# A change to a kernel

A Trainium2 kernel in raw Bass. Each change is traced through the code before it is run; then its result is given, and at the end why.

## The inputs

From the reference program:

~~~python
D_MODEL = 1024
BATCH = 1
SEQ = 256
DEPTH = 2
MEM_LEN = 256
EPS = 1e-6
D_FF = 2816
CONV_WIDTH = 3
CONV_CH = D_MODEL // 2
SWA_HEADS = 8
SWA_KV_HEADS = 2
SWA_HEAD_DIM = 64
WINDOW = 128
MOBA_HEADS = 8
MOBA_KV_HEADS = 4
MOBA_HEAD_DIM = D_MODEL // MOBA_HEADS
MOBA_BLOCK = 256
MOBA_TOPK = 3
MOBA_Q_CHUNK = 16
REL_BUCKETS = 32
REL_MAX_DIST = 128
REL_HEADS = SWA_HEADS
XA_HEADS = 4
XA_HEAD_DIM = 128
XA_W = XA_HEADS * XA_HEAD_DIM
N_EVEN = (DEPTH + 1) // 2
N_ODD = DEPTH // 2
SWA_Q_W = SWA_HEADS * SWA_HEAD_DIM
SWA_KV_W = SWA_KV_HEADS * SWA_HEAD_DIM
EVEN_IN = 3 * CONV_CH + SWA_Q_W + 2 * SWA_KV_W
EVEN_MIX = CONV_CH + SWA_Q_W
MOBA_Q_W = MOBA_HEADS * MOBA_HEAD_DIM
MOBA_KV_W = MOBA_KV_HEADS * MOBA_HEAD_DIM
ODD_IN = MOBA_Q_W + 2 * MOBA_KV_W
DEPTH_2 = 1
CHUNK = 64
D_PLE = 256
D_CONV = 512
CONV_WIDTH_2 = 31
N_HEADS_GLA = 4
D_GLA_K = 256
D_GLA_V = 512
HEAD_K = D_GLA_K // N_HEADS_GLA
HEAD_V = D_GLA_V // N_HEADS_GLA
GATE_RANK = 16
GATE_TAU = 16.0
def setup_inputs(seed=0):
    out = dict(first_inputs(seed))
    for name, value in second_inputs(seed + 1).items():
        if name != "x":
            out[name + "_2"] = value
    return out
def setup_inputs(seed=0):
    import zlib
    import numpy as np
    out = dict(_drawn_inputs(seed))
    spreads = {}
    factors = {'ffn1_norm': 3.516,
     'ev_sinks': 4.247,
     'xa_norm': 8.0,
     'mem_norm': 8.0,
     'ffn2_norm': 5.214,
     'conv_b_2': 3.878,
     'conv_ln_g_2': 3.096,
     'conv_ln_b_2': 8.0,
     'gate_b_2': 3.905,
     'gla_norm_2': 3.432,
     'ffn2_norm_2': 3.567,
     'ple_norm_2': 7.155}
    for name, (base, spread) in spreads.items():
        noise = np.random.default_rng([zlib.crc32(name.encode()), seed]).standard_normal(out[name].shape)
        drawn = base * np.exp(spread * noise) if base else spread * noise
        out[name] = __import__('jax').numpy.asarray(drawn.astype(out[name].dtype))
    for name, factor in factors.items():
        out[name] = (out[name] * factor).astype(out[name].dtype)
    return out
~~~

## The kernel

This version passes the check below. Parts that the changes do not touch are left out, as marked.

~~~python
from contextlib import ExitStack
import numpy as np
import concourse.bass as bass
from concourse import mybir
P = 128
T = 256
NT = T // P
D = 1024
KD = D // P
FF = 2816
UC = 256
NJ = FF // UC
# ... lines 13 to 29 left out
ROWS, COLS, PAIRED, RANK, WIDE = "rows", "cols", "paired", "rank", "wide"
GATE_RANK = 16
CONV_TAPS = 31
CONV_GROUP = 32
CONV_STRIPS = P // CONV_GROUP
CONV_STEPS = 8
# ... lines 36 to 44 left out
ACT = mybir.ActivationFunctionType
AX = mybir.AxisListType
VECTORS, COL_OF, _at = [], {}, 0
for _input, _name, _n in (("ffn1_norm", "ffn1", 16), ("mem_norm", "mem", 8), ("mix_norm", "mix", 16),
# ... lines 49 to 62 stand in the diff
    large = 16 + (np.log(nf / np.float32(16)) / np.float32(np.log(8.0)) * np.float32(16)).astype(np.int32)
    b = np.where(d < 16, d, np.minimum(large, 31))
    return [int(np.argmax(b == n)) for n in range(32)] + [256]
def rows_of_vector(ap):
# ... lines 67 to 72 left out
    def next(self, name, n=1):
        self.seen[name] += n
        self.eng.wait_ge(self.sems[name], self.seen[name])
    def skip(self, name, n):
        self.seen[name] += n
def build(nc, a, out):
    units = []
    def col_unit(w, c0):
        units.append((COLS, w.rearrange("(k p) f -> p k f", p=P)[:, :, c0:c0 + UC]))
# ... lines 82 to 86 left out
    def ffn_units(gate, up, down):
        col_unit(gate, 0)
        col_unit(up, 0)
        for j in range(1, NJ):
            col_unit(gate, j * UC)
            col_unit(up, j * UC)
# ... lines 93 to 98 left out
    def cols_of(w, c0, n):
        for c in range(c0, c0 + n, UC):
            col_unit(w, c)
# ... lines 102 to 104 left out
    for l in range(2):
        ffn(a["ffn1_w_gate"][l], a["ffn1_w_up"][l], a["ffn1_w_down"][l])
        if l == 0:
# ... lines 108 to 111 left out
            for c in (512, 1024, 2048):
                col_unit(w, c)
            for c in (768, 1280, 0, 256):
                col_unit(w, c)
# ... lines 116 to 133 left out
    for c in (1024, 1280, 0, 512, 256, 768):
        col_unit(w, c)
    wide_units(w, 1536)
    for c in (2048, 2304):
        col_unit(w, c)
# ... lines 139 to 153 left out
    with ExitStack() as ctx:
        def sb(name, shape, dt=F32):
            return ctx.enter_context(nc.sbuf_tensor(name, shape, dt))
        raw = sb("raw", [P, RAW, 2 * HALF])
        w_hi = sb("w_hi", [P, SPL, HALF], F32R)
        w_lo = sb("w_lo", [P, SPL, HALF], F32R)
        x = sb("x", [P, NT, D])
        xT = sb("xT", [P, KD, 2, T], F32R)
        xT_hi, xT_lo = xT[:, :, 0, :], xT[:, :, 1, :]
        yT_hi = sb("yT_hi", [P, KD, T], F32R)
        yT_lo = sb("yT_lo", [P, KD, T], F32R)
        memT_hi = sb("memT_hi", [P, KD, T], F32R)
        memT_lo = sb("memT_lo", [P, KD, T], F32R)
        hid_hi = sb("hid_hi", [P, 4, T], F32R)
        hid_lo = sb("hid_lo", [P, 4, T], F32R)
# ... lines 169 to 175 stand in the diff
        diag = sb("diag", [P, NT, P])
        scale_row = sb("scale_row", [P, T])
        small = sb("small", [P, 256])
        rank_w = sb("rank_w", [P, T])
        rank_x = sb("rank_x", [P, T])
        table = sb("table", [8, 32])
        spread = sb("spread", [8, 384])
        bank = ctx.enter_context(nc.psum_tensor("bank", [P, 8, 512], F32))
        mean_sq, rstd = small[:, 0:2], small[:, 2:4]
        both_gains = small[:, 212:220]
# ... lines 186 to 197 left out
        mem_in = arena[:, 8192:10240].rearrange("p (t d) -> p t d", t=NT)
        junk = arena[:, 0:1024]
        result = arena[:, 0:2048].rearrange("p (t d) -> p t d", t=NT)
# ... lines 201 to 206 left out
        q_sb = arena[:, 6144:8192].rearrange("p (h t) -> p h t", t=T)
        k_sb = arena[:, 8192:9216].rearrange("p (h t) -> p h t", t=T)
        v_sb = arena[:, 9216:10240].rearrange("p (t d) -> p t d", t=NT)
# ... lines 210 to 215 stand in the diff
        conv_v = arena[:, 9472:9988].rearrange("p (n c) -> p n c", n=2)
        conv_b = arena[:, 10240:11264].rearrange("p (n c) -> p n c", n=2)
        conv_y = arena[:, 11264:12288].rearrange("p (n c) -> p n c", n=2)
        PAD = CONV_TAPS - 1
        glu = arena[:, 0:4 * GLU_WIDTH].rearrange("p (n c) -> p n c", n=4)
        conv_acc = arena[:, 1152:2176].rearrange("p (n c) -> p n c", n=4)
# ... lines 222 to 224 left out
        g_v = arena[:, 4224:5248].rearrange("p (t d) -> p t d", t=NT)
        g_r = arena[:, 5248:6272].rearrange("p (t d) -> p t d", t=NT)
# ... lines 227 to 232 left out
        ones = arena[:, 11904:12032]
# ... lines 234 to 239 left out
        o_nat = arena[:, 9344:10368].rearrange("p (t d) -> p t d", t=NT)
        p_in = arena[:, 6144:6656].rearrange("p (t c) -> p t c", t=NT)
        squares = arena[:, 7168:9216].rearrange("p (t d) -> p t d", t=NT)
        ple_gate = arena[:, 9216:11264].rearrange("p (t d) -> p t d", t=NT)
# ... lines 244 to 251 left out
        names = """vectors_loaded first_gains_loaded first_gains_psum x_loaded x1_loaded first_part_loaded second_part_loaded first_hi_ready first_lo_ready mem_loaded table_loaded sinks_loaded gain_loaded rank_loaded
            p_loaded gla_gain_loaded spread_stored spread_shifted bias_loaded out_stored
            pool_const spread_ready bias_masked gla_const rank_zero rows_zero tap_diags
            vectors_psum cols_ready
# ... lines 256 to 262 stand in the diff
        sem = {n: ctx.enter_context(nc.semaphore(n)) for n in names}
        raw_ready = [ctx.enter_context(nc.semaphore(f"raw_ready{i}")) for i in range(RAW)]
        block = ctx.enter_context(nc.Block())
        def d_bank(t, n):
# ... lines 267 to 290 left out
        def _(sp):
# ... lines 292 to 324 left out
            while u < len(units):
                if done < len(ffns) and u == ffns[done][0]:
# ... lines 327 to 333 left out
                    if u == 0:
# ... lines 335 to 337 left out
                        sp.dma_start(gain_row[:, :], a["final_norm"].rearrange("(a n) -> a n", a=1).to_broadcast([P, D]))\
                            .then_inc(sem["gain_loaded"], 16)
# ... lines 340 to 363 left out
        def _(pool):
            pool.memset(ident[:, :], 0.0).then_inc(sem["pool_const"], 1)
# ... lines 366 to 371 left out
            pool.wait_ge(sem["half_done"], 10)
# ... lines 373 to 389 left out
            for r in range(CONV_STRIPS):
                taps = a["conv_w_2"][0, r * CONV_STEPS:min((r + 1) * CONV_STEPS, CONV_TAPS), :]
                n = taps.shape[0] * (4 * P // CONV_GROUP)
                pool.dma_start(col_rows[0:n, 1, r * CONV_GROUP:(r + 1) * CONV_GROUP],
                               taps.rearrange("j (s c) -> (j s) c", c=CONV_GROUP)).then_inc(sem["vectors_loaded"], 16)
# ... lines 395 to 404 left out
            for n, m in enumerate((conv_c[:, 0, :], conv_u, conv_c[:, 1, :], conv_u, conv_b[:, 0, :], conv_b[:, 1, :])):
                pool.wait_ge(sem["nat_sb"], (1, 2, 4, 5, 6, 7)[n])
# ... lines 407 to 409 left out
            pool.wait_ge(sem["max_ready"], 6)
            pool.dma_start(bias[:, :, :], by_distance).then_inc(sem["bias_loaded"], 16)
            pool.wait_ge(sem["half_done"], 2 * ffns[3][0] + 16)
# ... lines 413 to 441 left out
            for n in range(2):
                pool.wait_ge(sem["nat_sb"], NAT_BEFORE_2 + 1 + 2 * n)
# ... lines 444 to 467 left out
        def _(act):
            c = Counter(act, sem)
            v_next = [0]
            def split(i=None, v=None):
                v = v_next[0] if v is None else v
                if v >= n_half:
                    return
                slot = (v // 2) % RAW
                if v % 2 == 0:
                    need = landed[v // 2]
                    act.wait_ge(raw_ready[slot], need if i is None else need + 16 * LOOP_HALVES // 2 // RAW * i)
                if v >= SPL:
                    need = v - SPL + 1
                    act.wait_ge(sem["half_done"], need if i is None else need + LOOP_HALVES * i)
                src, hi, _ = raw_half(v)
                act.activation(hi, src, ACT.Copy).then_inc(sem["hi_ready"], 1)
                if i is None:
                    v_next[0] += 1
            def splits(n):
                for _ in range(n):
                    split()
# ... lines 489 to 516 left out
            def ffn_step(f, j, i=None, after_sums=None, after_hidden=None):
# ... lines 518 to 522 left out
                def gate_low():
                    act.wait_ge(sem["half_done"], plus(g_half + 2, LOOP_HALVES))
                    act.activation(gate_part[:, :, :], bank[:, 0:2, T:2 * T], ACT.Copy).then_inc(sem["gate_part_ready"], 1)
                def up_low():
                    act.wait_ge(sem["half_done"], plus(g_half + 4, LOOP_HALVES))
                    act.activation(up_part[:, :, :], bank[:, 2:4, T:2 * T], ACT.Copy).then_inc(sem["up_part_ready"], 1)
# ... lines 529 to 551 left out
                act.activation(hid_hi[:, 2 * jb:2 * jb + 2, :], hidden[:, jb, :].rearrange("p (s t) -> p s t", s=2),
                               ACT.Copy).then_inc(sem["hidden_hi_ready"], 1)
# ... lines 554 to 596 left out
            def evac(n, dst, b, func=ACT.Copy, src=None):
                act.wait_ge(sem["half_done"], n)
                src = bank[:, b, :] if src is None else src
                act.activation(dst, src, func).then_inc(sem["nat_sb"], 1)
            def evac_nat(n, dst, b, func=ACT.Copy):
                act.wait_ge(sem["half_done"], n)
                for t in range(NT):
                    last = act.activation(dst[:, t, :], halves(bank[:, b, :])[:, t, :], func, scale=rstd[:, t:t + 1])
                last.then_inc(sem["nat_sb"], 1)
            def evac_rows(n, dst, b, scaled=True):
                for t in range(NT):
                    if t == 0:
                        c.next("first_rows")
                    else:
                        act.wait_ge(sem["half_done"], n)
                    act.activation(dst[:, t, :], bank[:, b + t, :], ACT.Copy, scale=rstd[:, t:t + 1] if scaled else 1.0)\
                        .then_inc(sem["nat_sb"], 1)
            def halves(m):
                return m.rearrange("p (s t) -> p s t", s=2)
            def evac_q(n, b):
                act.wait_ge(sem["half_done"], n)
                act.activation(q_sb[:, 2 * b:2 * b + 2, :], halves(bank[:, b, :]), ACT.Copy).then_inc(sem["q_ready"], 1)
            def softmax_exp(groups, sinks, from_psum=False):
                for g, (t, heads, nk) in enumerate(groups):
                    c.next("max_ready")
# ... lines 622 to 631 left out
                    last.then_inc(sem["exp_ready"], 1)
                    yield g
            def probT_copies(groups, which):
                for g in range(len(groups)):
                    c.next("probT_psum")
                    if g % 2 == which:
                        act.activation(probT[:, g, :], bank[:, PROBT_BANK[g], :], ACT.Copy)\
                            .then_inc(sem["probT_even"], 1)
            def y_hi(n_banks, dst):
                for n in range(n_banks):
                    c.next("out_psum")
                    d, s = dst(n)
                    act.activation(d, s, ACT.Copy).then_inc(sem["y_hi_ready"], 1)
# ... lines 645 to 648 left out
            def first_split(v, ks, name):
                src, hi, _ = raw_half(v)
                act.activation(hi[:, ks, :], src[:, ks, :], ACT.Copy).then_inc(sem[name], 1)
            early, late = slice(0, 4), slice(4, KD)
            xT_his(COL_OF["ffn1"], xT_hi, ks=range(2))
            act.wait_ge(sem["first_part_loaded"], 16)
            first_split(0, early, "first_hi_ready")
            xT_his(COL_OF["ffn1"], xT_hi, ks=range(2, 4))
# ... lines 657 to 660 left out
            xT_his(COL_OF["ffn1"], xT_hi, ks=range(4, KD))
# ... lines 662 to 674 left out
            norm(COL_OF["mix"])
# ... lines 676 to 679 left out
            evac_q(v + 4, 1)
            splits(2)
            evac(v + 6, conv_c[:, 0, :], 6)
            splits(2)
# ... lines 684 to 694 stand in the diff
            evac(v + 12, conv_c[:, 1, :], 6)
            splits(2)
            next(soft)
# ... lines 698 to 708 left out
            for n in range(2):
                act.wait_ge(sem["conv_ready"], n + 1)
                act.activation(yT_hi[:, 2 * n:2 * n + 2, :], halves(conv_y[:, n, :]), ACT.Copy).then_inc(sem["y_hi_ready"], 1)
            splits(6)
            def cross(l):
                norm(COL_OF["xa"] + KD * l)
# ... lines 715 to 732 left out
            norm(COL_OF["ffn2"])
            ffn()
            norm(COL_OF["ffn1"] + KD)
            ffn()
            norm(COL_OF["mix"] + KD)
# ... lines 738 to 759 left out
            norm(COL_OF["ffn2"] + KD)
            ffn()
            def second_squares():
                for t in range(NT):
                    c.next("residual", 2)
                    mean_square(t)
                act.dma_start(gain_row[:, :], a["final_norm_2"].rearrange("(a n) -> a n", a=1).to_broadcast([P, D]))\
                    .then_inc(sem["gain_loaded"], 16)
# ... lines 768 to 787 left out
            def glu_store(pair):
                act.wait_ge(sem["glu_ready"], pair + 1)
# ... lines 790 to 793 left out
            def strip_loads(pair, name):
                act.wait_ge(sem["glu_stored"], 16 * (pair + 1))
# ... lines 796 to 802 left out
            for n in range(2):
# ... lines 804 to 807 left out
                act.wait_ge(sem["proj_sb"], PROJ_BEFORE_2 + 4 + n)
                m = sig_b[:, 2 * n:2 * n + 2, :]
                act.activation(m, m, ACT.Sigmoid).then_inc(sem["nat_sb"], 1)
                splits(2)
            def conv_evac(tile):
                c.next("conv_psum")
                at = COL_OF["conv_b_2"] + tile
                act.activation(conv_acc[:, tile, :], bank[:, CONV_BANK[tile], 0:T], ACT.Identity,
                               bias=cols[:, at:at + 1]).then_inc(sem["conv_evac"], 1)
# ... lines 817 to 820 left out
            act.activation(k_nat, bank[:, 4, :], ACT.Copy).then_inc(sem["k_nat_ready"], 1)
# ... lines 822 to 839 left out
            for pair in (slice(0, 2), slice(2, 4)):
# ... lines 841 to 847 left out
                act.activation(yT_hi[:, pair, :], conv_acc[:, pair, :], ACT.Copy).then_inc(sem["y_hi_ready"], 1)
# ... lines 849 to 870 left out
            act.wait_ge(sem["half_done"], n_half)
# ... lines 872 to 885 left out
        def _(dve):
            c = Counter(dve, sem)
            v_next = [0]
            def link(ins, name="dve_step"):
                ins.then_inc(sem[name], 1)
                c.next(name)
            def split(i=None, v=None):
                v = v_next[0] if v is None else v
                if v >= n_half:
                    return
                dve.wait_ge(sem["hi_ready"], v + 1 if i is None else v + 1 + LOOP_HALVES * i)
                src, hi, lo = raw_half(v)
                dve.tensor_tensor(lo, src, hi.bitcast(F32), ALU.subtract).then_inc(sem["lo_ready"], 1)
                if i is None:
                    v_next[0] += 1
            def splits(n):
                for _ in range(n):
                    split()
# ... lines 904 to 933 left out
            def norm(gain, scale, n_done, q_factor=None, n_splits=0, with_root=True):
                xT_los(gain, xT_hi, xT_lo, ks=range(4))
                dve.wait_ge(sem["half_done"], n_done)
# ... lines 937 to 948 left out
            def first_norm():
                dve.wait_ge(sem["gain_loaded"], 16)
# ... lines 951 to 963 left out
            def scaled(n, dst, b):
                dve.wait_ge(sem["half_done"], n)
                dve.tensor_tensor(dst, halves(bank[:, b, :]), scale_row[:, None, :].to_broadcast([P, 2, T]), ALU.mult)\
                    .then_inc(sem["proj_sb"], 1)
# ... lines 968 to 1045 left out
            def ffn(late=False):
# ... lines 1047 to 1054 left out
                if n_ffn[0] == 1:
# ... lines 1056 to 1059 left out
                    for part in range(2):
                        ffn_step(f, 5 + part, after_hidden=lambda: xT_los(COL_OF["mem"], memT_hi, memT_lo, by_bank=True,
# ... lines 1062 to 1070 left out
            def logits(groups, sinks, biased):
                for g, (t, heads, nk) in enumerate(groups):
                    c.next("scores")
                    nh = len(heads)
                    m = slice(4 * g, 4 * g + nh)
                    if biased:
# ... lines 1077 to 1080 left out
                        link(dve.tensor_reduce(top[:, m], dst, AX.X, ALU.max))
                    else:
                        link(dve.tensor_reduce(top[:, m], bank[:, XA_BANK + g, :].rearrange("p (h k) -> p h k", k=nk),
                                               AX.X, ALU.max))
                    if sinks:
                        link(dve.scalar_tensor_tensor(neg_max[:, m], top[:, m], -1.0,
                                                      neg_sink[:, heads[0]:heads[0] + nh], ALU.mult, ALU.min))
                        dve.tensor_tensor(sink_in[:, m], sink[:, heads[0]:heads[0] + nh], neg_max[:, m], ALU.add)\
                            .then_inc(sem["max_ready"], 1)
                    elif biased:
                        dve.tensor_scalar(neg_max[:, m], top[:, m], -1.0, None, ALU.mult).then_inc(sem["max_ready"], 1)
                    else:
                        dve.tensor_scalar(neg_max[:, m], top[:, m], q_scale[:, t:t + 1], -1.0, ALU.mult, ALU.mult)\
                            .then_inc(sem["max_ready"], 1)
                    yield g
            def normalise(groups, sinks):
                for g, (t, heads, nk) in enumerate(groups):
                    c.next("exp_ready")
# ... lines 1099 to 1106 left out
                    last.then_inc(sem["probs_ready"], 1)
                    yield g
            def probT_copies(groups, which):
                for g in range(len(groups)):
                    c.next("probT_psum")
                    if g % 2 == which:
                        dve.tensor_copy(probT[:, g, :], bank[:, PROBT_BANK[g], :]).then_inc(sem["probT_odd"], 1)
# ... lines 1114 to 1117 left out
                    dve.tensor_tensor(lo, src, hi.bitcast(F32), ALU.subtract).then_inc(sem["y_lo_ready"], 1)
            def memory_rstd():
                c.next("mean_sq", 2)
                rsqrt(mem_rstd, mem_sq, small[:, 4:6], small[:, 6:8], done="mem_rstd_ready")
# ... lines 1122 to 1129 stand in the diff
                dve.wait_ge(sem[hi_name], n)
                src, hi, lo = raw_half(v)
                dve.tensor_tensor(lo[:, ks, :], src[:, ks, :], hi[:, ks, :].bitcast(F32), ALU.subtract)\
                    .then_inc(sem[lo_name], 1)
            early, late = slice(0, 4), slice(4, KD)
            xT_los(COL_OF["ffn1"], xT_hi, xT_lo, ks=range(2))
            first_split(0, early, "first_hi_ready", 1, "first_lo_ready")
            xT_los(COL_OF["ffn1"], xT_hi, xT_lo, ks=range(2, 4))
# ... lines 1138 to 1140 left out
            xT_los(COL_OF["ffn1"], xT_hi, xT_lo, ks=range(4, KD))
# ... lines 1142 to 1150 left out
            norm(COL_OF["mix"], scale=0.5, n_done=end, q_factor=0.125)
# ... lines 1152 to 1157 left out
            split()
# ... lines 1159 to 1164 left out
            def conv_taps(n):
                y = halves(conv_y[:, n, :])
                w = COL_OF["conv_w"]
                for i in range(2):
                    ch = 2 * n + i
                    link(dve.tensor_scalar(y[:, i, :], conv_v[:, i, 0:T], cols[:, w + ch:w + ch + 1], None, ALU.mult))
                    for j in (1, 2):
                        wj = w + 4 * j + ch
                        link(dve.scalar_tensor_tensor(y[:, i, :], conv_v[:, i, j:j + T], cols[:, wj:wj + 1],
                                                      y[:, i, :], ALU.mult, ALU.add))
            dve.wait_ge(sem["half_done"], v + 9)
            dve.tensor_tensor(swa_k, bank[:, 4, 0:T], scale_row[:, :], ALU.mult).then_inc(sem["proj_sb"], 1)
            conv_product(0)
            split()
# ... lines 1179 to 1184 left out
            split()
# ... lines 1186 to 1267 left out
            norm(COL_OF["ffn2"] + KD, scale=1.0, n_done=end)
# ... lines 1269 to 1272 left out
            norm(COL_OF["mix_2"], scale=0.5, n_done=end)
# ... lines 1274 to 1277 left out
            dve.wait_ge(sem["half_done"], v + 2)
            dve.tensor_tensor(rank_x[:, :], bank[:, 0, 0:T], scale_row[:, :], ALU.mult).then_inc(sem["proj_sb"], 1)
# ... lines 1280 to 1285 left out
            for i in range(2):
                g = COL_OF["gate_b_2"] + i
                link(dve.tensor_scalar(g_z[:, i * T:(i + 1) * T], bank[:, 7, i * T:(i + 1) * T], cols[:, g:g + 1],
# ... lines 1289 to 1301 left out
            dve.wait_ge(sem["proj_sb"], P1 + 3)
# ... lines 1303 to 1312 left out
            def glu_product(n):
                dve.wait_ge(sem["nat_sb"], NAT_BEFORE_2 + 2 + 2 * n)
# ... lines 1315 to 1318 left out
            w, at = COL_OF["first_taps"], COL_OF["conv_b_2"]
            def taps(lo, hi):
                for j in range(lo, hi):
                    if j == 0:
                        link(dve.tensor_scalar(conv_acc[:, 0, :], glu[:, 0, 0:T], cols[:, w:w + 1], cols[:, at:at + 1],
                                               ALU.mult, ALU.add), "conv_tap")
                    else:
                        link(dve.scalar_tensor_tensor(conv_acc[:, 0, :], glu[:, 0, j:j + T], cols[:, w + j:w + j + 1],
                                                      conv_acc[:, 0, :], ALU.mult, ALU.add), "conv_tap")
# ... lines 1328 to 1334 left out
                    dst = score[:, h, :].rearrange("p (n t) -> p n t", n=4)
                    mask = m.bitcast(U32)[:, None, :].to_broadcast([P, 4, P])
                    link(dve.copy_predicated(dst, mask, bank[:, banks[h], :].rearrange("p (n t) -> p n t", n=4)),
                         "score_ready")
# ... lines 1339 to 1345 stand in the diff
                s = slice(i * P, (i + 1) * P)
                link(dve.scalar_tensor_tensor(state[:, 1, s], state[:, 0, s], decay[:, 4 * i + 1:4 * i + 2],
                                              bank[:, 7, s], ALU.mult, ALU.add))
            for i in range(2):
# ... lines 1350 to 1354 left out
            dve.wait_ge(sem["gla_gain_loaded"], 16)
            def gate_gain(n):
                dve.wait_ge(sem["nat_sb"], NAT_BEFORE_2 + 7 + n)
                part = slice(n * T, (n + 1) * T)
# ... lines 1359 to 1365 stand in the diff
                                       AX.X, ALU.add))
            link(dve.tensor_scalar(o_ms, o_ms, 1.0 / P, None, ALU.mult))
            rsqrt(o_rstd, o_ms, small[:, 200:208], small[:, 220:228])
            dve.wait_ge(sem["conv_psum"], 1)
            by_head = o_nat.rearrange("p t (i h d) -> p h t i d", i=2, h=2)
            for h in range(2):
# ... lines 1372 to 1385 stand in the diff
            split()
            c.next("var_psum")
            square, y, u = k_end[:, 0:T], k_end[:, T:2 * T], e_end[:, T:2 * T]
            link(dve.tensor_scalar(square, bank[:, 2, 0:T], EPS, None, ALU.add))
# ... lines 1390 to 1399 left out
            for pair in pairs:
                dve.scalar_tensor_tensor(centred[:, pair, :], centred[:, pair, :], -ROOT_SCALE,
                                         ln_rstd[:, None, :].to_broadcast([P, 2, T]), ALU.mult, ALU.mult)\
                    .then_inc(sem["ln_ready"], 1)
            split()
            y_lo(2, lambda n: (yT_lo[:, pairs[n], :], conv_acc[:, pairs[n], :], yT_hi[:, pairs[n], :]))
            splits(5)
            add_residual(1.0, between=split)
            norm(COL_OF["ffn2_2"], scale=1.0, n_done=v + 30)
            diagonal()
            end = ffn()
            norm(COL_OF["ple_2"], scale=0.5, n_done=end, with_root=False)
            splits(10)
            rstd_of_both("ple_rstd_ready")
            dve.wait_ge(sem["gain_loaded"], 32)
            dve.wait_ge(sem["half_done"], n_half - 4)
# ... lines 1416 to 1420 left out
            def with_gain(t, c0, c1, part):
                dve.wait_ge(sem["gate_added"], part + 1)
                dve.scalar_tensor_tensor(result[:, t, c0:c1], x[:, t, c0:c1], -ROOT_SCALE, gain_row[:, c0:c1],
# ... lines 1424 to 1461 left out
        def _(pe):
            c = Counter(pe, sem)
            v_next = [0]
            def split_ready(v, i):
                pe.wait_ge(sem["lo_ready"], v + 1 if i is None else v + 1 + LOOP_HALVES * i)
            def products(dst, lhs, rhs, start, stop, shared=False):
                for n, (l, r) in enumerate(((0, 0), (0, 1), (1, 0))):
                    last = pe.matmul(dst, lhs[l], rhs[r], start=start and n == 0, stop=stop and n == 2,
                                     skip_group_check=shared)
                return last
            def w_cols(v, k, n=P):
                return tuple(m[:, v % SPL, k * n:(k + 1) * n] for m in (w_hi, w_lo))
            def xk(xs, k):
                return tuple(m[:, k, :] for m in xs)
            X, Y, MEM, HID = (xT_hi, xT_lo), (yT_hi, yT_lo), (memT_hi, memT_lo), (hid_hi, hid_lo)
            def opening(vs, product, before_last=None):
                for n, v in enumerate(vs):
                    split_ready(v, None)
# ... lines 1480 to 1485 left out
                for n in range(len(vs)):
# ... lines 1487 to 1492 left out
                    last.then_inc(sem["half_done"], 1)
            def two_units(before_last=None):
                vs = [take() for _ in range(4)]
                opening(vs, lambda n, k: products(bank[:, n // 2, (n % 2) * T:(n % 2 + 1) * T], w_cols(vs[n], k),
                                                  xk(X, k), n % 2 == 0 and k == 0, k == KD - 1, shared=True), before_last)
            def transposed(v, dst, xs, i=None):
                split_ready(v, i)
                for k in range(KD):
                    last = products(dst, w_cols(v, k), xk(xs, k), k == 0, k == KD - 1)
                last.then_inc(sem["half_done"], 1)
            def wide_product(v, b, k):
                hi, lo = w_cols(v, k)
# ... lines 1505 to 1510 left out
            def wide(v, b, i, between=None):
                split_ready(v, i)
                for k in range(KD):
# ... lines 1514 to 1526 stand in the diff
                return v_next[0] - 1
            def col_unit(b, xs):
                for f in range(2):
                    transposed(take(), bank[:, b, f * T:(f + 1) * T], xs)
            def nat_unit(b, xs):
                v = take()
                split_ready(take(), None)
                slot = v % SPL
                for t in range(NT):
                    for k in range(KD):
                        last = products(bank[:, b, t * UC:(t + 1) * UC], tuple(m[:, k, t * P:(t + 1) * P] for m in xs),
                                        tuple(m[:, slot:slot + 2, k * P:(k + 1) * P] for m in (w_hi, w_lo)),
                                        k == 0, k == KD - 1)
                last.then_inc(sem["half_done"], 2)
            def wide_rows(b, xs):
                for n in range(4):
                    v = take()
                    split_ready(v, None)
                    for t in range(NT):
                        for i in range(2):
                            k = 2 * n + i
                            last = products(bank[:, b + t, :], tuple(m[:, k, t * P:(t + 1) * P] for m in xs),
                                            w_cols(v, i, 512), k == 0, k == KD - 1)
                        if n == 3 and t == 0:
                            last.then_inc(sem["first_rows"], 1)
                    last.then_inc(sem["half_done"], 1)
            def row_half(v, out_of, ys, tile, start, stop, i=None, before_second=None):
                split_ready(v, i)
                for t in range(NT):
                    if t == 1 and before_second is not None:
                        before_second()
                    for n in range(2):
                        last = products(out_of(t, n), tuple(m[:, tile, t * P:(t + 1) * P] for m in ys),
                                        w_cols(v, n, 512), start, stop)
                last.then_inc(sem["half_done"], 1)
            def x_transposes(t, ks):
                for k in ks:
                    last = pe.transpose(bank[:, k, t * P:(t + 1) * P], x[:, t, k * P:(k + 1) * P], ident[:, :])
                    if t == 1:
                        last.then_inc(sem["xT_psum"], 1)
            def rest_of_x():
                c.next("residual", 2)
                for t in range(NT):
                    x_transposes(t, range(4, KD))
            def last_rows(v, ys, tile):
                split_ready(v + 1, None)
                def group(t, n, ss):
                    for s in ss:
                        last = products(d_bank(t, n), tuple(m[:, tile + s, t * P:(t + 1) * P] for m in ys),
                                        w_cols(v + s, n, 512), False, s == 1)
                        if t == 1 and n == 1:
                            last.then_inc(sem["half_done"], 1)
# ... lines 1579 to 1588 left out
            def row_units(n_tiles, ys):
                for tile in range(n_tiles - 2):
                    row_half(take(), d_bank, ys, tile, tile == 0, False)
                last_rows(take(), ys, n_tiles - 2)
                take()
# ... lines 1594 to 1598 left out
            def ffn(late=False, first_up=None, loaded=False):
# ... lines 1600 to 1625 left out
                if loaded:
                    for pair in ((0, 1), (2, 3)):
                        for n in pair:
# ... lines 1629 to 1633 left out
                            if n == 0:
                                pe.wait_ge(sem["x1_loaded"], 16)
                                for t in range(NT):
                                    x_transposes(t, range(4, KD))
                        for n in pair:
# ... lines 1639 to 1643 left out
                            last.then_inc(sem["half_done"], 1)
# ... lines 1645 to 1666 left out
            def score_groups(groups, q_of, k_of, which=None, b0=0):
                for g in range(len(groups)) if which is None else which:
# ... lines 1669 to 1671 left out
                    last.then_inc(sem["scores"], 1)
            def score_pair(groups, pair, q_of, k_of):
                (t, heads, nk), (_, others, _) = (groups[g] for g in pair)
                for n in range(len(heads)):
                    for g, h in zip(pair, (heads[n], others[n])):
                        last = pe.matmul(bank[:, g, n * nk:(n + 1) * nk], q_of(h, t), k_of(h, nk), start=True, stop=True)
                        if n == len(heads) - 1:
                            last.then_inc(sem["scores"], 1)
            def transpose_probs(groups):
                for g, (t, heads, nk) in enumerate(groups):
                    if PROBT_BANK[g] in (6, 7):
                        c.next("nat_sb")
                    c.next("probs_ready")
                    for blk in range(4):
                        last = pe.transpose(bank[:, PROBT_BANK[g], blk * P:(blk + 1) * P],
                                            prob[:, g, blk * P:(blk + 1) * P], ident[:, :])
                    last.then_inc(sem["probT_psum"], 1)
            def values(groups, v_of, out_of, last_of):
                for g, (t, heads, nk) in enumerate(groups):
                    c.next("probT_odd" if g % 2 else "probT_even")
# ... lines 1692 to 1696 left out
                        if (t, h) in last_of:
                            last.then_inc(sem["out_psum"], 1)
            def vectors():
# ... lines 1700 to 1708 stand in the diff
                    .then_inc(sem["vectors_psum"], 1)
            def memory(part):
                if part == 0:
                    c.next("mem_normed", 2)
                pe.wait_ge(sem["up_summed"], 6 + part)
                for k in range(4 * part, 4 * part + 4):
                    for t in range(NT):
                        at = (k % 2) * T + t * P
                        last = pe.transpose(bank[:, 2 + k % 4 // 2, at:at + P], mem_in[:, t, k * P:(k + 1) * P], ident[:, :])
                    if k % 2:
                        last.then_inc(sem["xT_psum"], 1)
            def transpose_p():
                pe.wait_ge(sem["p_loaded"], 16)
                for k in range(2):
                    for t in range(NT):
                        last = pe.transpose(bank[:, 5, k * T + t * P:k * T + (t + 1) * P],
                                            p_in[:, t, k * P:(k + 1) * P], ident[:, :])
                last.then_inc(sem["out_psum"], 1)
            def keep_busy(n):
                for _ in range(n):
                    pe.transpose(bank[:, 5, 0:P], ident[:, :], ident[:, :])
# ... lines 1730 to 1732 left out
            pe.transpose(bank[:, 7, T:T + FIRST_COLS], col_rows[0:FIRST_COLS, 0, :], ident[0:FIRST_COLS, 0:FIRST_COLS])\
                .then_inc(sem["first_gains_psum"], 1)
            c.next("cols_ready")
            pe.wait_ge(sem["x_loaded"], 16)
            for k in range(4):
                for t in range(NT):
                    x_transposes(t, (k,))
            keep_busy(8)
            ffn(loaded=True)
            two_units()
            scale_broadcast(5)
# ... lines 1744 to 1760 stand in the diff
                col_unit(b, X)
            transpose_probs(SWA_GROUPS)
            values(SWA_GROUPS, lambda h, kb: swa_v[:, kb, 64 * (h // 4):64 * (h // 4) + 64],
# ... lines 1764 to 1766 left out
            row_half(take(), d_bank, Y, 4, True, False, before_second=lambda: c.next("y_lo_ready", 2))
            row_half(take(), d_bank, Y, 5, False, False)
            c.next("y_lo_ready")
            for tile in (6, 7):
                row_half(take(), d_bank, Y, tile, False, False)
            c.next("y_lo_ready", 2)
            for tile in (0, 1):
                row_half(take(), d_bank, Y, tile, False, False)
            last_rows(take(), Y, 2)
            take()
            def cross(l):
                two_units()
                if l == 0:
                    for b in (4, 5):
                        col_unit(b, MEM)
                for which in ((0, 1), (2, 3)):
                    c.next("q_ready")
                    if l == 0:
                        c.next("nat_sb")
# ... lines 1786 to 1793 left out
                for tile in (0, 1):
                    row_half(take(), d_bank, Y, tile, tile == 0, False)
                c.next("y_lo_ready")
                last_rows(take(), Y, 2)
                take()
# ... lines 1799 to 1802 left out
            col_unit(2, X)
            scale_broadcast(7)
            for b in (3, 4, 5):
                col_unit(b, X)
            for which in ((0, 1, 2), (3, 4, 5)):
                c.next("q_ready", 3 if which[0] == 0 else 1)
                c.next("proj_sb")
                score_groups(MOBA_GROUPS, lambda h, t: q_sb[:, h, t * P:(t + 1) * P],
                             lambda h, nk: k_sb[:, h // 2, 0:nk], which)
            wide_rows(6, X)
            for b in (6, 7):
                c.next("nat_sb")
                col_unit(b, MEM)
# ... lines 1816 to 1820 left out
            for tile in range(4):
                row_half(take(), d_bank, Y, tile, tile == 0, False)
            c.next("y_lo_ready", 2)
            for tile in (4, 5):
                row_half(take(), d_bank, Y, tile, False, False)
            last_rows(take(), Y, 6)
            take()
# ... lines 1828 to 1830 left out
            rank_v = (take(), take())
            q_v = (take(), take())
            def rank_half(n, first_wait):
# ... lines 1834 to 1838 left out
                last.then_inc(sem["half_done"], 1)
# ... lines 1840 to 1850 left out
            q_part(0, range(4, KD)).then_inc(sem["half_done"], 1)
            q_part(1, range(4, KD)).then_inc(sem["half_done"], 1)
# ... lines 1853 to 1877 left out
            c.next("nat_sb", 3)
            for tt in range(NT):
                for i in range(2):
                    last = pe.transpose(bank[:, 4, (2 * tt + i) * P:(2 * tt + i + 1) * P],
                                        k_end[:, i * T + tt * P:i * T + (tt + 1) * P], ident[:, :])
            last.then_inc(sem["k_nat_psum"], 1)
            c.next("proj_sb", 2)
            wide_rows(1, X)
            c.next("proj_sb")
            nat_unit(5, X)
# ... lines 1888 to 1898 left out
            c.next("nat_sb", 3)
# ... lines 1900 to 1913 left out
            for tt in range(NT):
# ... lines 1915 to 1933 left out
            nat_unit(4, X)
            conv_tile(3)
            c.next("gated", 2)
            for head in range(4):
                for tt in range(NT):
                    at = (head % 2) * T + tt * P
                    last = pe.transpose(bank[:, OUT_BANKS[head // 2], at:at + P], o_nat[:, tt, head * P:(head + 1) * P],
                                        ident[:, :])
# ... lines 1942 to 1950 stand in the diff
            row_half(take(), d_bank, Y, 4, True, False)
            c.next("var_in", 2)
            for n in range(4):
                last = pe.matmul(bank[:, 2, 0:T], ones, sq_c[:, n, :], start=n == 0, stop=n == 3)
            last.then_inc(sem["var_psum"], 1)
            for tile in (5, 6, 7):
                row_half(take(), d_bank, Y, tile, False, False)
            c.next("y_lo_ready")
            for tile in (0, 1):
                row_half(take(), d_bank, Y, tile, False, False)
            c.next("y_lo_ready")
            last_rows(take(), Y, 2)
            take()
# ... lines 1964 to 1966 left out
            for tile in range(4):
                v = take()
                split_ready(v, None)
                for t in range(NT):
                    for n in range(2):
                        if tile == 0:
                            c.next("xT_lo_ready")
                        last = products(gate_bank(t, n), tuple(m[:, tile, t * P:(t + 1) * P] for m in X),
                                        w_cols(v, n, 512), tile == 0, False)
                last.then_inc(sem["half_done"], 1)
# ... lines 1977 to 1979 left out
            for tile in range(2):
                row_half(take(), d_bank, Y, tile, tile == 0, tile == 1)
            vs = [take() for _ in range(4)]
            split_ready(vs[-1], None)
            for t in range(NT):
                for n in range(2):
                    for v, tile in zip(vs, range(4, KD)):
                        last = products(gate_bank(t, n), tuple(m[:, tile, t * P:(t + 1) * P] for m in X),
                                        w_cols(v, n, 512), False, tile == KD - 1)
                        if t == 1 and n == 1:
                            last.then_inc(sem["half_done"], 1)
# ... lines 1991 to 2006 left out
~~~

## The check

Each version is built for the chip and then run in the instruction-level simulator with its race detector on. The run must end, and the outputs must be finite and agree with the reference within bounds. A version can fail by a data race, a semaphore race, a deadlock, NaN or inf, wrong values, a read of memory that it has not written, or a refusal by the build. The simulator fills memory that was never written with NaN and refuses most reads of bytes that still belong to an earlier tile.

## Change 1, to the kernel above

~~~diff
--- before.py
+++ after.py
@@ -49,14 +49,13 @@
                           ("xa_norm", "xa", 16), ("ffn2_norm", "ffn2", 16), ("ffn1_norm_2", "ffn1_2", 8),
                           ("mix_norm_2", "mix_2", 8), ("ffn2_norm_2", "ffn2_2", 8), ("ple_norm_2", "ple_2", 8),
                           ("ev_conv_w", "conv_w", 12), ("conv_b_2", "conv_b_2", 4), ("conv_ln_g_2", "ln_g_2", 4),
-                          ("conv_ln_b_2", "ln_b_2", 4), ("conv_w_2", "conv_w_2", 128), ("gate_b_2", "gate_b_2", 2)):
+                          ("conv_ln_b_2", "ln_b_2", 4), ("conv_w_2", "conv_w_2", 128), ("gate_b_2", "gate_b_2", 2), ("final_norm", "final", 8)):
     VECTORS.append((_input, _n, _at))
     COL_OF[_name] = _at
     _at += _n
 COL_OF["first_taps"] = _at
 N_COLS = _at + 31
 FIRST_COLS = 24
-GAIN_AT = 296
 def bucket_starts():
     d = np.arange(256)
     nf = np.maximum(d, 1).astype(np.float32)
@@ -169,7 +168,7 @@
         arena = sb("arena", [P, 12288])
         bias = sb("bias", [P, 8, T])
         gain_row = sb("gain_row", [P, D])
-        cols = sb("cols", [P, 292])
+        cols = sb("cols", [P, 300])
         ident = sb("ident", [P, P])
         unit_sq = sb("unit_sq", [P, P])
         one_of_group = sb("one_of_group", [P, CONV_GROUP])
@@ -210,6 +209,7 @@
         mem_k = arena[:, 10240:11264].rearrange("p (h t) -> p h t", t=T)
         mem_v = arena[:, 11264:12288].rearrange("p (t d) -> p t d", t=NT)
         col_rows = arena[:, 2176:2560].rearrange("p (a c) -> p a c", a=3)
+        swa_vT = arena[:, 8960:9216]
         swa_k, swa_v = k_sb[:, 0, :], arena[:, 9216:9472].rearrange("p (t d) -> p t d", t=NT)
         conv_c = arena[:, 7168:8192].rearrange("p (n c) -> p n c", n=2)
         conv_u = arena[:, 8448:8960]
@@ -256,7 +256,7 @@
             hi_ready lo_ready half_done
             residual mean_sq mem_rstd_ready mem_normed diag_ready scale_psum scale_ready scaled xT_psum xT_hi_ready xT_lo_ready acc_ready
             gate_part_ready up_part_ready gate_summed up_summed gate_scaled up_scaled act_gate_ready hidden_ready hidden_hi_ready hidden_lo_ready
-            q_ready proj_sb nat_sb scores first_rows max_ready exp_ready probs_ready probT_psum probT_even probT_odd
+            q_ready proj_sb nat_sb vT_ready v_psum scores first_rows max_ready exp_ready probs_ready probT_psum probT_even probT_odd
             out_psum y_hi_ready y_lo_ready conv_v_ready conv_ready conv_tap dve_step act_step
             rank_psum decays gla_operands gla_scores score_ready kv_psum states_ready ln_ready
             k_nat_psum k_nat_ready glu_ready glu_stored first_strips_loaded second_strips_loaded conv_psum conv_evac o_square gated mean_psum var_in var_psum gate_ready gate_added with_gain first_guess pool_root ple_rstd_ready final_sq_ready final_rstd_ready act_result dve_result""".split()
@@ -684,11 +684,13 @@
             evac(v + 8, conv_u, 7)
             splits(1)
             act.wait_ge(sem["half_done"], v + 10)
+            act.activation(swa_vT, bank[:, 4, T:2 * T], ACT.Copy).then_inc(sem["vT_ready"], 1)
+            splits(1)
+            c.next("v_psum")
             for t in range(NT):
-                last = act.activation(swa_v[:, t, :], bank[:, 5, t * P:(t + 1) * P], ACT.Copy,
+                last = act.activation(swa_v[:, t, :], bank[:, 7, t * P:(t + 1) * P], ACT.Copy,
                                       scale=rstd[:, t:t + 1])
             last.then_inc(sem["nat_sb"], 1)
-            splits(1)
             soft = softmax_exp(SWA_GROUPS, True)
             for _ in range(4):
                 next(soft)
@@ -1122,8 +1124,8 @@
             def vector_columns():
                 c.next("vectors_psum")
                 link(dve.tensor_copy(cols[:, FIRST_COLS:N_COLS], bank[:, 0, FIRST_COLS:N_COLS]))
-                g = COL_OF["ffn1_2"]
-                link(dve.tensor_tensor(both_gains, cols[:, g:g + KD], bank[:, 0, GAIN_AT:GAIN_AT + KD], ALU.mult), "cols_ready")
+                g, final = COL_OF["ffn1_2"], COL_OF["final"]
+                link(dve.tensor_tensor(both_gains, cols[:, g:g + KD], cols[:, final:final + KD], ALU.mult), "cols_ready")
             dve.wait_ge(sem["first_gains_psum"], 1)
             link(dve.tensor_copy(cols[:, 0:FIRST_COLS], bank[:, 7, T:T + FIRST_COLS]), "cols_ready")
             def first_split(v, ks, hi_name, n, lo_name):
@@ -1339,7 +1341,7 @@
             splits(2)
             taps(0, 10)
             splits(2)
-            taps(10, 16)
+            taps(10, 13)
             c.next("kv_psum")
             link(dve.tensor_copy(state[:, 0, :], bank[:, 6, 0:T]))
             for i in range(2):
@@ -1359,7 +1361,7 @@
                 link(dve.tensor_tensor(g_r[:, :, part], g_r[:, :, part],
                                        gla_gain[:, None, part].to_broadcast([P, NT, T]), ALU.mult))
             gate_gain(0)
-            taps(16, 21)
+            taps(13, 21)
             c.next("o_square", 2)
             for h in range(2):
                 link(dve.tensor_reduce(o_ms[:, 4 * h:4 * h + 4], score[:, h, :].rearrange("p (n t) -> p n t", n=4),
@@ -1372,14 +1374,15 @@
                 src = bank[:, OUT_BANKS[h], :].rearrange("p (t i d) -> p t i d", t=2, i=2)
                 rs = o_rstd[:, 4 * h:4 * h + 4].rearrange("p (t i) -> p t i", t=2)[:, :, :, None]
                 link(dve.tensor_tensor(by_head[:, h], src, rs.to_broadcast([P, 2, 2, P]), ALU.mult))
-            taps(21, CONV_TAPS)
+            taps(21, 26)
             gate_gain(1)
             for n in range(2):
                 part = o_nat[:, :, n * T:(n + 1) * T]
                 dve.tensor_tensor(part, part, g_r[:, :, n * T:(n + 1) * T], ALU.mult).then_inc(sem["gated"], 1)
-            split()
+            taps(26, CONV_TAPS)
             y_lo(2, lambda n: (yT_lo[:, 4 + 2 * n:6 + 2 * n, :], halves(bank[:, OUT_BANKS[n], :]),
                                yT_hi[:, 4 + 2 * n:6 + 2 * n, :]))
+            split()
             c.next("mean_psum")
             dve.tensor_tensor(centred[:, :, :], conv_acc[:, :, :], bank[:, 1, None, 0:T].to_broadcast([P, 4, T]),
                               ALU.subtract).then_inc(sem["var_in"], 1)
@@ -1514,13 +1517,6 @@
                     if k == 4 and between is not None:
                         between()
                     last = wide_product(v, b, k)
-                last.then_inc(sem["half_done"], 1)
-            def natural(v, dst, xs):
-                split_ready(v, None)
-                for t in range(NT):
-                    for k in range(KD):
-                        last = products(dst[:, t, :], tuple(m[:, k, t * P:(t + 1) * P] for m in xs), w_cols(v, k),
-                                        k == 0, k == KD - 1)
                 last.then_inc(sem["half_done"], 1)
             def take():
                 v_next[0] += 1
@@ -1700,9 +1696,6 @@
                 pe.wait_ge(sem["gate_summed"], NJ)
                 pe.wait_ge(sem["vectors_loaded"], 16 * (len(VECTORS) - 2 + CONV_STRIPS))
                 n = N_COLS - 2 * P
-                pe.wait_ge(sem["gain_loaded"], 16)
-                for k in range(KD):
-                    pe.transpose(bank[:, 0, GAIN_AT + k:GAIN_AT + k + 1], gain_row[0:1, k * P:(k + 1) * P], ident[0:1, 0:1])
                 pe.transpose(bank[:, 0, 0:P], col_rows[:, 0, :], ident[:, :])
                 pe.transpose(bank[:, 0, P:2 * P], col_rows[:, 1, :], ident[:, :])
                 pe.transpose(bank[:, 0, 2 * P:N_COLS], col_rows[0:n, 2, :], ident[0:n, 0:n])\
@@ -1744,17 +1737,21 @@
             col_unit(6, X)
             col_unit(7, X)
             pe.wait_ge(sem["scale_ready"], 2)
-            transposed(take(), bank[:, 4, 0:T], X)
-            natural(take(), bank[:, 5, 0:T].rearrange("p (t f) -> p t f", t=NT), X)
+            col_unit(4, X)
             c.next("q_ready", 2)
             c.next("proj_sb")
             for pair in ((0, 1), (2, 3), (4, 5)):
-                if 5 in pair:
-                    c.next("nat_sb", 3)
                 score_pair(SWA_GROUPS, pair,
                            lambda h, t: q_sb[64 * (h // 4):64 * (h // 4) + 64, h % 4, t * P:(t + 1) * P],
                            lambda h, nk: swa_k[64 * (h // 4):64 * (h // 4) + 64, 0:nk])
+                if 0 in pair:
+                    c.next("nat_sb", 2)
+                    c.next("vT_ready")
+                    for t in range(NT):
+                        last = pe.transpose(bank[:, 7, t * P:(t + 1) * P], swa_vT[:, t * P:(t + 1) * P], ident[:, :])
+                    last.then_inc(sem["v_psum"], 1)
             col_unit(6, X)
+            c.next("nat_sb")
             col_unit(7, X)
             for b in (6, 7):
                 c.next("nat_sb")
@@ -1942,9 +1939,10 @@
                 if head % 2:
                     last.then_inc(sem["out_psum"], 1)
             c.next("conv_evac", 3)
-            pe.wait_ge(sem["conv_tap"], CONV_TAPS)
-            for n in range(4):
-                last = pe.matmul(bank[:, 1, 0:T], ones, conv_acc[:, n, :], start=n == 0, stop=n == 3)
+            for n in (1, 2, 3, 0):
+                if n == 0:
+                    pe.wait_ge(sem["conv_tap"], CONV_TAPS)
+                last = pe.matmul(bank[:, 1, 0:T], ones, conv_acc[:, n, :], start=n == 1, stop=n == 0)
             last.then_inc(sem["mean_psum"], 1)
             c.next("nat_sb", 2)
             c.next("y_lo_ready", 2)
~~~

### Trace

1. Hunks in order.
- VECTORS gains `("final_norm", "final", 8)`. `GAIN_AT` goes.
- `cols` grows from 292 to 300 columns.
- New view `swa_vT = arena[:, 8960:9216]`.
- New semaphores `vT_ready` and `v_psum`.
- ScalarE copies bank 4 `T:2T` to `swa_vT`, splits once, waits `v_psum`, then builds `swa_v` from bank 7 instead of bank 5.
- `both_gains` comes from two `cols` slices.
- Tap ranges move: 10-13, 13-21, 21-26, 26-31. One DVE `split()` moves behind `y_lo`.
- `natural` is removed. The `gain_loaded` wait and the gain transposes leave `vectors()`.
- PE uses `col_unit(4, X)` and transposes v into bank 7. The `nat_sb` waits are redistributed.
- The mean matmuls run n = 1, 2, 3, 0, with the `conv_tap` wait before n = 0.

2. Column table. Sizes 16+8+16+16+16+8+8+8+8+12+4+4+4+128+2 give 258, so `final` is 258..265 and `first_taps` is 266. `N_COLS` = 297, and the last tap column is 296, inside 300. In `vectors()`, n = 297-256 = 41, so the last transpose reads rows 0..40 of `col_rows` slot 2 and writes bank 0 columns 256..296, within 512. The wait `len(VECTORS) - 2 + CONV_STRIPS` goes from 15-2+4 = 17 to 18 DMAs, which fits one more vector load. The loading loop and `rows_of_vector` are left out, so the handling of a one-dimensional `final_norm` is not visible.

3. Does `both_gains` read columns not yet written? `link(dve.tensor_copy(cols[:, FIRST_COLS:N_COLS], ...))` increments `dve_step` and waits on it before the multiply. Columns 72..79 and 258..265 both lie inside that copy. The link closes the read.

4. Removed `gain_loaded` wait on PE. PE no longer reads `gain_row`. DVE still has `dve.wait_ge(sem["gain_loaded"], 16)` in `first_norm`, so its read keeps a wait of its own.

5. Space for `swa_vT`. `conv_u` ends at 8960, `swa_v` starts at 9216, and `swa_k` is 8192:8448, so the neighbours do not overlap. `mem_in` (8192:10240) covers it earlier, but PE reads that before the projections whose `half_done` ScalarE awaits. Other arena views are left out. The writer is the ScalarE copy; the reader is PE after `c.next("vT_ready")`.

6. Values. `col_unit(4, X)` puts k-transposed in columns 0:256 and v-transposed in 256:512. It increments `half_done` once per half, so v+9 and v+10 keep their meaning. `swa_vT` is [128 channels, 256 tokens]; each transpose gives tokens by channels in bank 7, scaled by `rstd[:, t:t + 1]`. That matches the old natural product. The second group's start flag clears bits over the bank, but the first group is already complete, so its data stay.

7. Bank 7 and deadlock. PE issues pair (0,1), waits `nat_sb` 2 (the copies from banks 6 and 7), then `vT_ready`, then writes bank 7 and signals `v_psum`. ScalarE has signalled both `nat_sb` and `vT_ready` before waiting `v_psum`. ScalarE's third `nat_sb` follows its bank 7 read, and PE takes it before `col_unit(7, X)`. Pair (4,5) writes banks 4 and 5: bank 4 has been read by DVE (`proj_sb`) and by ScalarE (`vT_ready`), and bank 5 no longer holds v. No cycle appears.

8. Bank 4 during `col_unit`. DVE, unchanged, runs `dve.wait_ge(sem["half_done"], v + 9)` and then `dve.tensor_tensor(swa_k, bank[:, 4, 0:T], ...)`. Formerly half v+10 went to bank 5, so bank 4 was quiet once v+9 fired. Now `for f in range(2)` takes half f = 0 to v+9, and PE goes straight on to f = 1: 8 × 3 matmuls into bank 4 columns 256:512, on all 128 partitions. Does anything hold PE until DVE has read? Between the two halves PE waits only `split_ready`, that is `lo_ready` for the next half. `c.next("proj_sb")`, which would order PE after the DVE read, stands after `col_unit(4, X)`.

9. Could `lo_ready` give that order? It would only if DVE produced that half's low part after `swa_k`. The next shown split follows `conv_product(0)`, while splits are prepared ahead in a ring of `SPL` slots. The DVE split count here lies partly in left-out lines, so this order is not proven. A zero lookahead would stall PE behind DVE at this half, which the prepared ring is built to avoid. With any lookahead, the DVE read and the PE writes of bank 4 are unordered.

10. The columns are disjoint; does that help? The Trainium skill's PSUM page says TensorE writing and VectorE reading one bank in the same quadrant collide even at different columns, that the hardware does not arbitrate, and that semaphores must guard by bank and quadrant. Both accesses cover all four quadrants.

11. A second pair: ScalarE reads bank 4 `T:2T` at v+10, while the DVE read released at v+9 need not have ended. No printed wait of ScalarE on `proj_sb` stands between them. The same page counts read against read by two engines as a collision, so this is the same weak spot.

12. Taps and mean. The ranges cover 0..31 without a gap, each tap linked on `conv_tap`. PE runs n = 1, 2, 3 after `conv_evac` 3; tile 0 waits for 31. Start is at n = 1 and stop at n = 0, so the sum is whole. DVE reaches taps 26-31 after signalling `gated`, and PE needs `gated` before those matmuls, so no cycle arises there.

13. Moved split. `y_lo` needs `y_hi_ready`, which needs `out_psum`, which PE issues after `nat_unit(4, X)`. The wait in `gate_gain(1)` on `NAT_BEFORE_2 + 8` appears to follow that unit's evacuation, so the moved half is not one it needs. `row_half(take(), d_bank, Y, 4, ...)` comes after the mean matmuls, and the split runs before DVE waits `mean_psum`.

14. Weighing. The v path computes the right numbers and its handshakes close. The leading fault is bank 4: v+9 now releases DVE while PE fills the other half of the same bank. The doubt is the left-out DVE split count, which might order the two. Forecast: a PSUM bank conflict between the `swa_k` read and the second half of `col_unit(4, X)`, reported as a data race.

Verdict before the run: it fails with a data race (chance of passing: 36 in 100).

### Result

The version failed with a data race.

~~~text
PsumBankConflict: PSUM bank conflict (core 0): DVE READ(bank) and the earlier PE WRITE(bank) both use PSUM bank 4, partitions 0-31, and nothing orders them: the earlier instruction is PE instruction #1278 and engine DVE is only synchronized with PE instructions through #1259.
Prior Instruction I-7024 :  PE Matmult out=[dt.float32@bank_set+2304:[[4096, 128], [1, 256]]] in=[dt.float32r@xT_set+3072:[[4096, 128], [1, 256]], dt.float32r@w_hi_set+3840:[[6144, 128], [1, 128]]] start_tensor_calc=False stop_tensor_calc=False tile_size=(128, 128) tile_position=(0, 0) 
Current Instruction I-3414 : DVE TensorTensor wait:S[half_done]>=75 out=[dt.float32@arena_set+8192:[[12288, 128], [1, 256]]] in=[dt.float32@bank_set+2048:[[4096, 128], [1, 256]], dt.float32@scale_row_set:[[256, 128], [1, 256]]] op=AluOpType.mult  update:S[proj_sb]++1
~~~

## Trying a fix

Step 8 found it: I-3414 waits `half_done` >= 75, v + 9, while PE #1278 writes offset 2304, bank 4's second half. Step 11's ScalarE read also needs ordering. Waiting on `vT_ready` supplies both orders; v + 10 alone would supply only the first.

~~~diff
--- before.py
+++ after.py
@@ -1175,5 +1175,5 @@
                         link(dve.scalar_tensor_tensor(y[:, i, :], conv_v[:, i, j:j + T], cols[:, wj:wj + 1],
                                                       y[:, i, :], ALU.mult, ALU.add))
-            dve.wait_ge(sem["half_done"], v + 9)
+            dve.wait_ge(sem["vT_ready"], 1)
             dve.tensor_tensor(swa_k, bank[:, 4, 0:T], scale_row[:, :], ALU.mult).then_inc(sem["proj_sb"], 1)
             conv_product(0)
~~~

ScalarE signals `vT_ready` after its wait for v + 10, so both halves and its own read of bank 4 precede the DVE read. PE had already run a matmul of the second half before I-3414, so its DVE split comes earlier and no cycle over `lo_ready` is expected. PE still takes `proj_sb` before reusing bank 4. The remaining risk is a race in left-out arena uses of `swa_vT` or in the later tap and mean hunks. Chance of passing: 82 in 100.

The patched version passed the check.

The run confirms that no fault is left for the check to report; the patched version was not run on a chip. The patch cures the fault: `vT_ready` follows both PE halves and ScalarE's read of bank 4. It keeps the whole change but gives up the overlap of DVE's k read with the v half and that ScalarE read. Another place, not run, is PE, awaiting `proj_sb` between the halves of `col_unit(4, X)`. Whether step 11's pair alone would fail was not tested.

## Why change 1 failed

The rule is the PSUM page's, as step 10 gives it: two engines on one bank and quadrant need an order between them, whatever the columns. In the passing kernel `natural` put v in bank 5, so bank 4 was quiet after v + 9.

A chip could be harmed where the two accesses overlap in time (not run): that page says a collision raises `PSUM_COLLISION`, and that a colliding reader mostly gets wrong data.

The trace in hindsight. Steps 8 and 10 decided it and hold.

Step 9's doubt, whether `lo_ready` ordered the pair through left-out DVE splits, is settled: those splits come early enough for PE to run the v half before DVE's read, so they give no order.

Step 11's second pair, ScalarE's and DVE's reads of bank 4, is not named by the message, so likely only; the patched version orders it through `vT_ready`. Steps 2 and 5 rested partly on left-out lines, and step 13's "appears to follow" was a guess.

To carry over. When two products that had separate PSUM banks are packed into halves of one bank on the same quadrants, check that the reader released after the first half is awaited before the matmuls of the second half begin, or is released only after them; disjoint columns do not separate them. Where the two halves have readers on different engines, order those reads against each other too.
